# A change to a kernel

A Trainium2 kernel in Tile for eight cores. Each change is traced through the code before it is run; then its result is given, and at the end why.

## The inputs

From the reference program:

~~~python
D_MODEL = 1024
BATCH = 1
SEQ = 256
DEPTH = 2
N_A_LAYERS = DEPTH // 2
N_B_LAYERS = DEPTH - N_A_LAYERS
EPS = 1e-6
GLA_HEADS = 4
GLA_QK_TOT = D_MODEL // 2
GLA_V_TOT = D_MODEL
GLA_DK = GLA_QK_TOT // GLA_HEADS
GLA_DV = GLA_V_TOT // GLA_HEADS
GLA_GATE_RANK = 16
GLA_TAU = 16.0
GLA_CHUNK = 64
GLA_SPLITS = [GLA_QK_TOT, 2 * GLA_QK_TOT, 2 * GLA_QK_TOT + GLA_V_TOT, 2 * GLA_QK_TOT + 2 * GLA_V_TOT]
GLA_IN_TOT = 2 * GLA_QK_TOT + 2 * GLA_V_TOT + GLA_GATE_RANK
FOX_HD = 64
FOX_HEADS = D_MODEL // FOX_HD
FOX_BLOCK = 128
KV_SPLITS = [D_MODEL, 2 * D_MODEL]
KV_TOT = 2 * D_MODEL + FOX_HEADS
PEER_HEADS = 8
PEER_KEYS = 128
PEER_N = PEER_KEYS * PEER_KEYS
PEER_TOPK = 16
PEER_DHALF = 128
PEER_DQ = 2 * PEER_DHALF
PEER_CHUNK = 128
kernel_name = "yoco_gla_fox_peer_hybrid"
_drawn_inputs = setup_float32
def setup_float32(seed: int = 0) -> dict:
    key = jax.random.key(0)
    ks = jax.random.split(key, 20)
    f32 = jnp.float32
    D = D_MODEL
    nrm = lambda k, shp, sc: jax.random.normal(k, shp, f32) * sc
    return {
        'x': nrm(ks[0], (BATCH, SEQ, D), 1.0),
        'norm_mix': 1.0 + nrm(ks[1], (DEPTH, D), 0.02),
        'norm_ffn': 1.0 + nrm(ks[2], (DEPTH, D), 0.02),
        'gla_w_in': nrm(ks[3], (N_A_LAYERS, D, GLA_IN_TOT), D ** -0.5),
        'gla_w_g2': nrm(ks[4], (N_A_LAYERS, GLA_GATE_RANK, GLA_QK_TOT), GLA_GATE_RANK ** -0.5),
        'gla_b_g': nrm(ks[5], (N_A_LAYERS, GLA_QK_TOT), 0.5),
        'gla_norm_o': 1.0 + nrm(ks[6], (N_A_LAYERS, GLA_V_TOT), 0.02),
        'gla_w_o': nrm(ks[7], (N_A_LAYERS, GLA_V_TOT, D), 0.5 * GLA_V_TOT ** -0.5),
        'kv_norm': 1.0 + nrm(ks[8], (D,), 0.02),
        'kv_w': nrm(ks[9], (D, KV_TOT), D ** -0.5),
        'fox_b_f': jax.random.uniform(ks[10], (FOX_HEADS,), f32, 1.0, 4.0),
        'fox_w_q': nrm(ks[11], (N_B_LAYERS, D, D), D ** -0.5),
        'fox_w_o': nrm(ks[12], (N_B_LAYERS, D, D), 0.5 * D ** -0.5),
        'peer_w_q': nrm(ks[13], (DEPTH, D, PEER_HEADS * PEER_DQ), D ** -0.5),
        'peer_sub_keys': nrm(ks[14], (DEPTH, PEER_HEADS, 2, PEER_KEYS, PEER_DHALF), PEER_DHALF ** -0.5),
        'peer_u': nrm(ks[15], (DEPTH, PEER_N, D), D ** -0.5),
        'peer_v': nrm(ks[16], (DEPTH, PEER_N, D), PEER_HEADS ** -0.5),
        'norm_final': 1.0 + nrm(ks[17], (D,), 0.02),
    }
def setup_float32(seed=0):
    import zlib
    import numpy as np
    out = dict(_drawn_inputs(seed))
    spreads = {}
    factors = {'kv_norm': 4.488, 'norm_final': 2.874}
    for name, (base, spread) in spreads.items():
        noise = np.random.default_rng([zlib.crc32(name.encode()), seed]).standard_normal(out[name].shape)
        drawn = base * np.exp(spread * noise) if base else spread * noise
        out[name] = __import__('jax').numpy.asarray(drawn.astype(out[name].dtype))
    for name, factor in factors.items():
        out[name] = (out[name] * factor).astype(out[name].dtype)
    return out
def setup_inputs():
    return {k: jnp.asarray(v).astype(jnp.bfloat16) for k, v in setup_float32(0).items()}
~~~

## The kernel

This version passes the check below. Parts that the changes do not touch are left out, as marked.

~~~python
from contextlib import ExitStack
from concourse import mybir
import concourse.bass as bass
BF = mybir.dt.bfloat16
F32 = mybir.dt.float32
HF = mybir.dt.float16
I32 = mybir.dt.int32
ALU = mybir.AluOpType
AF = mybir.ActivationFunctionType
AX = mybir.AxisListType
GROUP = [list(range(8))]
SP = ("core_a", "core_b", "hbm")
HEAD = ("core_a", "core_b")
EPS = 1e-6
LOGEXP = "natural_log_exp_and_others"
GELU = "gelu_and_others"
DEPTH = 3
def input_shard_spec():
    return {
        "peer_u": (None, SP, None),
        "peer_v": (None, SP, None),
        "peer_w_q": (None, None, SP),
        "peer_sub_keys": (None, SP, None, None, None),
        "gla_w_g2": (None, None, HEAD),
        "gla_b_g": (None, HEAD),
        "gla_norm_o": (None, SP),
        "gla_w_o": (None, None, SP),
        "fox_w_o": (None, None, SP),
        "fox_w_q": (None, None, SP),
        "fox_b_f": (SP,),
    }
SWITCH = 6.0
PE_COL, PE_TICK, PE_BUSY = 0.00052, 3.413, 3060
LOOK = 0.5
class Op:
    def __init__(self, eng, cost, run, reads, writes, seq, table=None):
        self.eng, self.cost, self.run, self.seq, self.table = eng, cost, run, seq, table
        self.reads, self.writes = reads, writes
        self.deps, self.succs, self.gates = set(), set(), []
        self.extra = 0.0
        self.result = None
        self.alts = None
        self.xfer, self.paced = 0.0, False
def region(ap):
    t, dims = ap.tensor, [list(d) for d in ap.ap]
    size = mybir.dt.size(ap.dtype)
    pitch = dims[0][0]
    if pitch <= 0:
        return (t.name, 0, 1 << 30, 0, 128)
    lo = (ap.offset % pitch) * size
    span = sum((n - 1) * st for st, n in dims[1:] if st > 0)
    p0 = ap.offset // pitch
    return (t.name, lo, lo + (span + 1) * size, p0, p0 + dims[0][1])
def overlap(a, b):
    return a[1] < b[2] and b[1] < a[2] and a[3] < b[4] and b[3] < a[4]
class Recorder:
    ENGINES = {"tensor": "PE", "vector": "DVE", "scalar": "ACT", "gpsimd": "Pool", "sync": "SP"}
    LAT = 0.2
    def __init__(self, tc):
        self.tc, self.real, self.ops, self.open = tc, tc.nc, [], None
        self.tiles = {}
        for attr, name in self.ENGINES.items():
            setattr(self, attr, Proxy(self, attr, name))
    def tile(self, t, tag, bufs):
        self.tiles[t.name] = (tag, bufs)
        return t
    def add(self, eng, cost, run, reads, writes, table=None, extra=0.0, gates=()):
        op = Op(eng, cost, run, reads, writes, len(self.ops), table)
        op.extra, op.gates = extra, list(gates)
        if self.open is not None:
            self.open.append(op)
        else:
            self.ops.append(op)
        return op
    def group(self):
        return Group(self)
    def after(self, op, *earlier):
        op.gates += [e for e in earlier if e is not None]
    def either(self, make):
        keep, self.open = self.open, []
        make("DVE")
        make("ACT")
        (a, b), self.open = self.open, keep
        op = self.add("DVE", a.cost, a.run, a.reads, a.writes)
        op.alts = {"DVE": (a.cost, a.run), "ACT": (b.cost, b.run)}
        return op
    def link(self):
        last = {}
# ... lines 89 to 102 left out
    def schedule(self):
# ... lines 104 to 120 left out
        for op in self.ops:
            op.ready = 0.0
            if not waiting[op] and op.eng != "SP":
                for e in op.alts or (op.eng,):
                    avail[e].append(op)
        order, table, spi = [], "E", 0
        columns, flying, wire = {}, [], 0.0
        def start_of(op):
            at = op.ready
            need = {}
            for t in tiles_of[op]:
                if t not in held:
                    need.setdefault(self.tiles[t][0], []).append(t)
            for tag, ts in need.items():
                if len(free[tag]) < len(ts):
                    return None
                at = max(at, sorted(free[tag])[len(ts) - 1])
            return at
        while len(order) < len(self.ops):
            best = None
            for e in engines:
                if e == "SP":
                    cand = [sp[spi]] if spi < len(sp) and not waiting[sp[spi]] else []
                else:
                    cand = avail[e]
# ... lines 146 to 203 left out
            for x in op.succs:
                x.ready = max(x.ready, done + (self.LAT if x.eng != op.eng else 0.07))
                waiting[x] -= 1
                if not waiting[x] and x.eng != "SP":
                    for e in x.alts or (x.eng,):
                        avail[e].append(x)
        order.sort(key=lambda op: (op.start, op.seq))
        return order
    def issue(self):
        E = mybir.EngineType
        order = self.schedule()
        with self.tc.manual_schedule(engines={E.PE, E.Activation, E.DVE, E.Pool, E.SP}):
            for op in order:
                if op.load:
                    self.real.scalar.preload_act_table_set(LOGEXP if op.load == "E" else GELU)
                op.result = op.run()
class Group:
    def __init__(self, rec):
        self.rec = rec
    def __enter__(self):
        self.rec.open = []
        return self
    def __exit__(self, *exc):
        parts, self.rec.open = self.rec.open, None
        reads = sum((p.reads for p in parts), [])
        writes = sum((p.writes for p in parts), [])
        self.op = self.rec.add(parts[0].eng, sum(p.cost for p in parts), lambda: [p.run() for p in parts][-1], reads, writes)
class Proxy:
    def __init__(self, rec, attr, name):
        self.rec, self.attr, self.name = rec, attr, name
    def __getattr__(self, method):
        eng = getattr(self.rec.real, self.attr)
        def call(*args, **kw):
            out = kw["out"] if "out" in kw else args[0]
            outs = [out] + ([kw["accum_out"]] if kw.get("accum_out") is not None else [])
            ins = [a for a in list(args) + list(kw.values()) if isinstance(a, bass.AP) and not any(a is o for o in outs)]
            func = next((a for a in args if isinstance(a, AF)), None)
            table = "E" if func in (AF.Exp, AF.Ln) else "G" if func in (AF.Gelu, AF.Tanh) else None
            return self.rec.add(self.name, cost_of(self.name, method, out, ins), lambda: getattr(eng, method)(*args, **kw), [region(a) for a in ins], [region(o) for o in outs], table)
        return call
def cost_of(eng, method, out, ins):
# ... lines 245 to 255 left out
    if eng == "Pool":
        return 0.5 if n == 1 else 0.08 + 0.0014 * n
    if method in ("tensor_scalar", "tensor_copy") and n > 128 and mybir.dt.size(out.dtype) == 2 and all(mybir.dt.size(a.dtype) == 2 for a in wide):
        return 0.12 + n * 0.00053
    if method == "reciprocal":
        return 0.07 + 0.006 * n
    if method == "tensor_tensor_scan":
        return 0.07 + 0.0021 * n
    return 0.06 + n * (0.00053 if half and n > 128 else 0.00105)
def in_psum(ap):
    return "PS" in str(ap.space)
class Kernel:
    def __init__(self, tc, ins, out, ctx):
        self.tc, self.nc, self.ins, self.out = tc, Recorder(tc), ins, out
        self.cst = ctx.enter_context(tc.sbuf_pool(name="cst", bufs=1))
        self.wts = ctx.enter_context(tc.sbuf_pool(name="wts", bufs=1))
        self.act = ctx.enter_context(tc.sbuf_pool(name="act", bufs=1))
        self.ps = ctx.enter_context(tc.psum_pool(name="ps", bufs=1))
        self.bulk, self.gate, self.paced, self.pe_last, self.block = [], None, False, None, {}
        self.res, self.ht, self.w, self.gr, self.bs, self.rb, self.rc, self.rx, self.og, self.hnp = [{} for _ in range(10)]
    def bank(self, name):
        return self.nc.tile(self.ps.tile([128, 512], F32, name=name, tag="bank", bufs=6), "bank", 6)
    def tbank(self, name, dt=HF):
        return self.nc.tile(self.ps.tile([128, 1024], dt, name=name, tag="tbank", bufs=2), "tbank", 2)
    def sb(self, shape, dt, name, tag=None, bufs=None):
        return self.nc.tile(self.act.tile(shape, dt, name=name, tag=tag or name, bufs=bufs), tag or name, bufs or 1)
    def t5(self, name, shape=None, dt=F32):
        return self.sb(shape or [128, 128], dt, name, tag="t5", bufs=16)
    def copy(self, dst, src, scale=None):
        def make(eng):
            if eng == "ACT":
                self.nc.scalar.activation(dst, src, AF.Copy, **({} if scale is None else {"scale": scale}))
            elif scale is None:
                self.nc.vector.tensor_copy(dst, src)
            else:
                self.nc.vector.tensor_scalar(dst, src, scale, None, ALU.mult)
        return self.nc.either(make)
    def open_block(self, name):
        blk = {"out": {}, "slot": {}}
        for hf in range(2):
            for kind in ("a0", "a1", "a2"):
                blk["out"][kind, hf] = self.sb([128, 8, 128], HF, f"{name}{kind}{hf}", tag="ag", bufs=8)
            blk["out"]["rx", hf] = self.sb([128, 3, 16], HF, f"{name}rx{hf}", tag="rx", bufs=2)
            blk["out"]["gr", hf] = self.sb([128, 8, 16, 16], HF, f"{name}gr{hf}", tag="gr", bufs=2)
            blk["out"]["vr", hf] = self.sb([128, 8, 128], HF, f"{name}vr{hf}", tag="vr", bufs=2)
        outs = [t[:] for t in blk["out"].values()]
        blk["slot"] = {k: i for i, k in enumerate(blk["out"])}
        def run():
            blk["cm"] = self.tc.collective(replica_groups=GROUP, shared_outs=outs, sems=len(outs))
            blk["cc"] = blk["cm"].__enter__()
        blk["open"] = self.nc.add("Pool", 0.3, run, [], [region(o) for o in outs], extra=1.5)
        self.nc.after(blk["open"], *self.block.get("sent", {}).values())
        blk["sent"], blk["left"] = {}, len(outs)
        self.block = blk
    def exchange(self, kind, hf, in_, **kw):
        blk = self.block
        out = blk["out"][kind, hf]
        def run():
            cc = blk["cc"]
            sem = cc.sems[blk["slot"][kind, hf]]
            inc = cc.remote_dma_broadcast_einops(out[:], in_, remote_sem=sem, **kw)
            cc.wait_inc(sem, inc, acquire=[out[:]])
            blk["left"] -= 1
            if not blk["left"]:
                blk["cm"].__exit__(None, None, None)
        src = region(in_)
        op = self.nc.add("Pool", 0.2, run, [src], [region(out[:])], extra=1.2 + 0.75 * (src[2] - src[1]) * (8 if "repeat" in kw else 1) / 2048)
        self.nc.after(op, blk["open"])
        if hf:
            self.nc.after(op, blk["sent"][kind, 0])
        blk["sent"][kind, hf] = op
        return out
    def gather(self, kind, src, hf):
        return self.exchange(kind, hf, src, repeat="R p f -> S p R f")
    def setup(self):
        nc, cst = self.nc, self.cst
        g = nc.gpsimd
        self.ident = cst.tile([128, 128], BF, name="ident")
        g.memset(self.ident[:], 1.0)
        g.affine_select(out=self.ident[:], in_=self.ident[:], pattern=[[-1, 128]], compare_op=ALU.is_equal, fill=0.0, base=0, channel_multiplier=1)
        self.ident16 = cst.tile([128, 128], HF, name="ident16")
        nc.vector.tensor_copy(self.ident16[:], self.ident[:])
        self.identf = cst.tile([128, 128], F32, name="identf")
        nc.vector.tensor_copy(self.identf[:], self.ident[:])
        self.ones16 = cst.tile([128, 128], HF, name="ones16")
        nc.vector.memset(self.ones16[:], 1.0)
        self.onesb = cst.tile([128, 1], BF, name="onesb")
        nc.vector.memset(self.onesb[:], 1.0 / 1024)
        self.onesf = cst.tile([128, 128], F32, name="onesf")
        nc.vector.memset(self.onesf[:], 1.0)
        self.mhalf = cst.tile([128, 1], F32, name="mhalf")
        nc.vector.memset(self.mhalf[:], -0.5)
        self.eps = cst.tile([128, 1], F32, name="eps")
        nc.vector.memset(self.eps[:], EPS)
        self.m01 = cst.tile([128, 128], BF, name="m01")
        g.memset(self.m01[:], 1.0)
        g.affine_select(out=self.m01[:], in_=self.m01[:], pattern=[[1, 128]], compare_op=ALU.is_ge, fill=0.0, base=0, channel_multiplier=-1)
        self.mneg = cst.tile([128, 128], BF, name="mneg")
        g.memset(self.mneg[:], 0.0)
        g.affine_select(out=self.mneg[:], in_=self.mneg[:], pattern=[[-1, 128]], compare_op=ALU.is_ge, fill=-1e30, base=0, channel_multiplier=1)
        self.iota_i = cst.tile([128, 256], I32, name="iota_i")
        g.iota(self.iota_i[:], pattern=[[0, 2], [1, 128]], base=0, channel_multiplier=0)
        self.iota_b = cst.tile([128, 128, 8], HF, name="iota_b")
        g.iota(self.iota_b[:], pattern=[[1, 128], [0, 8]], base=0, channel_multiplier=0, allow_small_or_imprecise_dtypes=True)
        self.sel = cst.tile([2, 2, 128], BF, name="sel")
        g.memset(self.sel[:], 1.0)
        g.affine_select(out=self.sel[:], in_=self.sel[:], pattern=[[-1, 2], [0, 128]], compare_op=ALU.is_equal, fill=0.0, base=0, channel_multiplier=1)
    def load(self, shape, src, name, pool=None, eng=None, tag=None, bufs=None, slow=False):
        pool = pool or self.wts
        t = self.nc.tile(pool.tile(shape, BF, name=name, tag=tag or name, bufs=bufs), tag or name, bufs or 1)
        self.dma(t[:], src, slow)
        return t
    def dma(self, dst, src, slow=False):
        r = region(dst)
        size = (r[2] - r[1]) * (r[4] - r[3])
        gates, self.gate = ([self.gate] if self.gate is not None else []), None
        paced = self.paced
        def run():
            inst = self.nc.real.sync.dma_start(out=dst, in_=src)
            info = mybir.DependencyInfo(mybir.DependencyClass.Sync, mybir.DependencyReason.DATA)
            for g in gates:
                self.tc.add_manual_dep(inst.ins, g.result.ins.name, info, reason="gate")
            if paced and len(self.bulk) >= DEPTH:
                self.tc.add_manual_dep(inst.ins, self.bulk[-DEPTH].ins.name, info, reason="pace")
            self.bulk.append(inst)
            return inst
        op = self.nc.add("SP", 0.37, run, [], [r], extra=2.0, gates=gates)
        op.xfer = size / (180e3 if slow else 330e3)
        op.paced = paced
    def kp(self, ap):
        return ap.rearrange("(k p) e -> p k e", p=128)
    def load_first(self):
        nc, ins = self.nc, self.ins
        xr = ins["x"][0].rearrange("(t p) d -> p t d", p=128)
        self.x = [self.load([128, 1024], xr[:, t, :], f"x{t}", pool=self.act, tag="big2", bufs=6) for t in range(2)]
        self.nr = [self.cst.tile([n, 128], BF, name=f"nrow{i}") for i, n in enumerate((16, 26))]
        self.dma(self.nr[0][:], ins["norm_mix"].rearrange("l (k p) -> (l k) p", p=128))
# ... lines 393 to 396 left out
        self.wl = self.load([128, 8, 16], self.kp(w[:, 3072:3088]), "wl")
        self.wk = self.load([128, 8, 128], self.kp(w[:, bass.ds(hd * 128 + 512, 128)]), "wk", slow=True)
        self.wg2 = self.load([16, 128], ins["gla_w_g2"][0], "wg2")
        self.wq = self.load([128, 8, 128], self.kp(w[:, bass.ds(hd * 128, 128)]), "wq", slow=True)
        self.dma(self.nr[1][24:25, :], ins["gla_b_g"][:, :])
        self.dma(self.nr[1][25:26, :], ins["gla_norm_o"][:, :])
        self.dma(self.nr[1][0:16, :], ins["norm_ffn"].rearrange("l (k p) -> (l k) p", p=128))
        self.dma(self.nr[1][16:24, :], ins["kv_norm"].rearrange("(k p) -> k p", p=128))
        self.wv = self.wts.tile([128, 8, 2, 128], BF, name="wv")
        self.dma(self.wv[:, :, 0, :], self.kp(w[:, bass.ds(pid * 128 + 1024, 128)]))
        self.dma(self.wv[:, :, 1, :], self.kp(w[:, bass.ds(hd * 512 + 1152 - pid * 128, 128)]))
        self.wr = self.load([128, 8, 128], self.kp(w[:, bass.ds(pid * 128 + 2048, 128)]), "wr", slow=True)
        self.u, self.v, self.wpq, self.sk, self.kt, self.wq16 = {}, {}, {}, {}, {}, {}
        self.u[0], self.v[0] = [], []
        self.paced = True
        self.load_u(0, range(4))
        self.xsl = self.load([128, 2, 128], xr[:, :, bass.ds(pid * 128, 128)], "xsl", pool=self.act)
        self.wo = {0: self.load([128, 8, 128], self.kp(ins["gla_w_o"][0]), "wo0", slow=True)}
        self.load_u(0, range(4, 8))
        self.load_route(0)
        self.load_u(0, range(8, 16))
    def load_second(self):
        nc, ins, pid = self.nc, self.ins, self.pid
        kv = ins["kv_w"]
        self.u[1], self.v[1] = [], []
        self.ff = self.load([128, 8, 2], self.kp(kv[:, bass.ds(pid * 2 + 2048, 2)]), "ff")
        self.fk = self.load([128, 8, 128], self.kp(kv[:, bass.ds(pid * 128, 128)]), "fk", slow=True, tag="wk")
        self.fq = self.load([128, 8, 128], self.kp(ins["fox_w_q"][0]), "fq", slow=True, tag="wq")
        self.fv = self.load([128, 8, 128], self.kp(kv[:, bass.ds(pid * 128 + 1024, 128)]), "fv", slow=True, tag="wr")
        bf = self.cst.tile([2, 1], BF, name="bf")
        self.dma(bf[:], ins["fox_b_f"].rearrange("(e o) -> e o", o=1))
        self.bff = self.cst.tile([2, 1], F32, name="bff")
        nc.vector.tensor_copy(self.bff[:], bf[:])
        self.wo[1] = self.load([128, 8, 128], self.kp(ins["fox_w_o"][0]), "wo1", slow=True, tag="wo0")
        self.gfin = self.cst.tile([128, 1024], BF, name="gfin")
        self.dma(self.gfin[:], ins["norm_final"][:].partition_broadcast(128))
        self.load_route(1)
        self.load_u(1, range(16))
    def load_u(self, layer, which):
        u = self.ins["peer_u"][layer].rearrange("(i p) d -> p i d", p=128)
        self.u[layer] += [self.load([128, 1024], u[:, i, :], f"u{layer}_{i}", tag="uv", bufs=22) for i in which]
    def load_v(self, layer):
        v = self.ins["peer_v"][layer].rearrange("(i p) d -> p i d", p=128)
        self.v[layer] = [self.load([128, 1024], v[:, i, :], f"v{layer}_{i}", tag="uv", bufs=22) for i in range(16)]
    def load_route(self, layer):
        self.wpq[layer] = self.load([128, 8, 256], self.kp(self.ins["peer_w_q"][layer]), f"wpq{layer}", tag="wpq", bufs=1)
        self.sk[layer] = self.load([128, 2, 128], self.ins["peer_sub_keys"][layer, 0].rearrange("c n d -> n c d"), f"sk{layer}", tag="sk", bufs=2)
    def prep_norms(self):
        self.nv = self.cst.tile([128, 42], BF, name="nv")
        self.nvf = self.cst.tile([128, 42], F32, name="nvf")
        for i, (lo, n) in enumerate(((0, 16), (16, 26))):
            tb = self.nc.tile(self.ps.tile([128, 1024], BF, name=f"tnv{i}", tag="bank", bufs=6), "bank", 6)
            self.nc.tensor.transpose(tb[:, 0:n], self.nr[i][:], self.ident[0:n, 0:n])
            self.nc.vector.tensor_copy(self.nv[:, lo:lo + n], tb[:, 0:n])
            self.nc.vector.tensor_copy(self.nvf[:, lo:lo + n], tb[:, 0:n])
    def fold(self, w, gi):
        n = w.shape[2]
        out = w[:].bitcast(HF)
        self.nc.gpsimd.tensor_tensor(out, w[:], self.nv[:, gi:gi + 8].unsqueeze(2).to_broadcast([128, 8, n]), ALU.mult)
        return out
    def prep_u(self, layer, gi):
        nc = self.nc
        ut = self.wts.tile([128, 8, 2048], HF, name=f"ut{layer}", tag="ut")
        self.ut = ut
        for q in range(2):
            for k in range(8):
                tb = self.tbank(f"tu{layer}_{q}_{k}", BF)
                with nc.group():
                  for e in range(8):
                    i = 8 * q + e
                    nc.tensor.transpose(tb[:, 128 * e:128 * e + 128], self.u[layer][i][:, 128 * k:128 * k + 128], self.ident[:])
                dst, g = ut[:, k, 1024 * q:1024 * q + 1024], self.nvf[:, gi + k:gi + k + 1]
                self.copy(dst, tb[:], g)
    def fold16(self, w, gi):
        out = w[:].bitcast(HF)
        for k in range(8):
            self.copy(out[:, k, :], w[:, k, :], self.nvf[:, gi + k:gi + k + 1])
        return out
    def prep_keys(self, layer):
        nc = self.nc
        tb = self.tbank(f"tk{layer}", BF)
        for c in range(2):
            nc.tensor.transpose(tb[:, 128 * c:128 * c + 128], self.sk[layer][:, c, :], self.ident[:])
        kt = self.sb([128, 2, 128], BF, f"kt{layer}", tag="kt", bufs=2)
        self.copy(kt[:].rearrange("p c n -> p (c n)"), tb[:, 0:256])
        self.kt[layer] = kt
    def proj(self, ps, w, h):
        with self.nc.group():
            for k in range(8):
                self.nc.tensor.matmul(ps, lhsT=w(k), rhs=h[:, k, :], start=k == 0, stop=k == 7)
    def stats(self, ht, name, key):
        nc = self.nc
        sq = self.sb([128, 8, 128], BF, "sq" + name, tag="big2", bufs=6)
        nc.scalar.activation(sq[:], ht[:], AF.Square)
        pn = self.bank("pn" + name)
        with nc.group():
          for k in range(8):
            nc.tensor.matmul(pn[:, 128:129], lhsT=sq[:, k, :], rhs=self.onesb[:], start=k == 0, stop=k == 7)
        v = self.sb([128, 1], F32, "rv" + name, tag="rv", bufs=2)
        rc = self.sb([128, 1], F32, "rc" + name, tag="rc", bufs=4)
        nc.scalar.activation(v[:], pn[:, 128:129], AF.Identity, bias=self.eps[:])
        nc.gpsimd.tensor_tensor(rc[:], v[:], self.mhalf[:], ALU.pow)
        self.rc[key] = rc
        dg = self.sb([128, 128], HF, "dg" + name, tag="dg", bufs=2)
        nc.vector.tensor_scalar(dg[:], self.ident16[:], rc[:], None, ALU.mult)
        nc.tensor.matmul(pn[:, 0:128], lhsT=self.ones16[:], rhs=dg[:], start=True, stop=True)
        rb = self.sb([128, 128], HF, "rb" + name, tag="rb", bufs=3)
        self.copy(rb[:], pn[:, 0:128])
        self.rb[key] = rb
    def input_norm(self):
        nc = self.nc
        ss = self.sb([128, 2], F32, "ss_x")
        rs = self.sb([128, 2], F32, "rs_x")
        raw, hns = [], []
# ... lines 511 to 516 left out
            hr = self.sb([128, 8, 128], HF, f"hr{t}", tag="big2", bufs=6)
            nc.vector.tensor_tensor(hr[:], tb[:].rearrange("p (k t) -> p k t", k=8), g, ALU.mult)
            raw.append(hr)
            junk = self.sb([128, 1024], BF, f"junk{t}", tag="big2", bufs=6)
# ... lines 521 to 530 left out
            hn = self.sb([128, 8, 128], HF, f"hn0_{t}", tag="big2", bufs=6)
# ... lines 532 to 534 left out
    def input_res(self):
        nc = self.nc
        tb = self.tbank("txs", BF)
        for t in range(2):
            nc.tensor.transpose(tb[:, 128 * t:128 * t + 128], self.xsl[:, t, :], self.ident[:])
            self.res[t] = self.sb([128, 128], F32, f"res0_{t}", tag="res", bufs=4)
            nc.vector.tensor_copy(self.res[t][:], tb[:, 128 * t:128 * t + 128])
    def gla(self, raw, hns):
        nc = self.nc
        V, S, PE = nc.vector, nc.scalar, nc.tensor
# ... lines 545 to 601 left out
        po = [self.bank(f"po{h}") for h in R2]
# ... lines 603 to 622 left out
            ob = self.sb([128, 128], HF, f"ob{h}", tag="ob", bufs=4)
            V.tensor_tensor(ob[:], sr[h][:], ro[h][:], ALU.mult)
            self.og[h] = self.gather("a0", ob[:], h)
    def out_proj(self, og, layer, hf):
        pw = self.bank(f"pw{layer}{hf}")
        self.proj(pw[:, 0:128], lambda k: self.wo[layer][:, k, :], og)
        self.ht[hf] = self.add_residual(pw[:, 0:128], f"m{layer}{hf}", hf)
    def add_residual(self, ps, name, hf, gather=True):
        nc = self.nc
        res = self.sb([128, 128], F32, "res" + name, tag="res", bufs=4)
        hb = self.sb([128, 128], HF, "hb" + name, tag="hb", bufs=3)
        self.last_hb = nc.vector.tensor_tensor(hb[:], ps, self.res[hf][:], ALU.add)
        nc.vector.tensor_tensor(res[:], ps, self.res[hf][:], ALU.add)
        self.res[hf] = res
        if not gather:
            return hb
        return self.gather("a1" if name[0] == "m" else "a2", hb[:], hf)
    def route(self, layer, hf, ht):
        nc = self.nc
        V, S = nc.vector, nc.scalar
        n = f"{layer}{hf}"
        T = lambda shape, dt, name: self.sb(shape, dt, name + n, tag="r" + name, bufs=2)
# ... lines 645 to 673 left out
        def pairs(o, a, b):
            yield o[:, 0:16], a[:, 0:1].to_broadcast([128, 16]), b
            yield o[:, 16:31], a[:, 1:16], b[:, 0:1].to_broadcast([128, 15])
            for lo, na, nb, at in ((1, 3, 7, 31), (4, 4, 2, 52)):
                yield o[:, at:at + na * nb].rearrange("p (a b) -> p a b", a=na), a[:, lo:lo + na].unsqueeze(2).to_broadcast([128, na, nb]), b[:, 1:1 + nb].unsqueeze(1).to_broadcast([128, na, nb])
# ... lines 679 to 692 left out
    def gates(self, layer, hf):
        nc = self.nc
        V, S = nc.vector, nc.scalar
        n = f"{layer}{hf}"
        T = lambda shape, dt, name: self.sb(shape, dt, name + n, tag="r" + name, bufs=2)
# ... lines 698 to 709 left out
        z = T([128, 1], F32, "z")
        V.tensor_scalar(dd[:], th[:], -1.0, 1.0, ALU.mult, ALU.add)
        V.reciprocal(dd[:], dd[:])
        V.scalar_tensor_tensor(ge[:], th[:], 1.0, dd[:], ALU.add, ALU.mult, accum_out=z[:])
        V.reciprocal(z[:], z[:])
        V.tensor_scalar(rt[:, 2, :], ge[:], z[:], None, ALU.mult)
        tr = self.tbank("trt" + n)
        nc.tensor.transpose(tr[0:48, 0:128], rt[:].rearrange("p q k -> p (q k)"), self.ident16[:])
        rs = T([48, 128], HF, "rs")
        self.copy(rs[:], tr[0:48, 0:128])
        self.rx[hf] = self.exchange("rx", hf, rs[:], rearrange="R (q k) (S t) -> S (R k) q t", sizes={"q": 3, "k": 16, "S": 8, "R": 8})
    def gate_matrix(self, layer, hf):
        nc = self.nc
        V, S = nc.vector, nc.scalar
# ... lines 724 to 726 left out
        for q in range(2):
            sl = slice(8 * q, 8 * q + 8)
            bc = lambda r: rx[:, r, sl].unsqueeze(1).to_broadcast([128, 128, 8])
            jo = self.sb([128, 128, 8], HF, f"jo{n}{q}", tag="jo", bufs=3)
            io = self.sb([128, 128, 8], HF, f"io{n}{q}", tag="io", bufs=3)
            V.tensor_tensor(io[:], self.iota_b[:], bc(0), ALU.is_equal)
            V.tensor_tensor(jo[:], self.iota_b[:], bc(1), ALU.is_equal)
            V.tensor_tensor(io[:], io[:], bc(2), ALU.mult)
            for b in range(2):
                pg = self.bank(f"pg{n}_{q}{b}")
                with nc.group():
                  for tt in range(4):
                    t = 4 * b + tt
                    nc.tensor.matmul(pg[:, 128 * tt:128 * tt + 128], lhsT=jo[:, :, t], rhs=io[:, :, t], start=True, stop=True)
                t0 = 8 * q + 4 * b
                self.copy(gs[:, :, :, t0:t0 + 4].rearrange("p s i t -> p t s i"), pg[:].rearrange("p (t s i) -> p t s i", t=4, s=8))
        self.gr[hf] = self.exchange("gr", hf, gs[:], rearrange="R p S i t -> S p R i t")
    def normed(self, layer, hf):
        self.hnp[hf] = self.sb([128, 8, 128], HF, f"hnp{layer}{hf}", tag="hnp", bufs=2)
        self.nc.vector.tensor_tensor(self.hnp[hf][:], self.ht[hf][:], self.rb[hf][:].unsqueeze(1).to_broadcast([128, 8, 128]), ALU.mult)
    def hidden(self, layer, hf):
        w = self.sb([128, 16, 128], HF, f"w{layer}{hf}", tag="w", bufs=2)
        self.w[hf] = w
        nc = self.nc
        for b in range(4):
            ph = self.bank(f"ph{layer}{hf}_{b}")
            for e in range(4):
                i = 4 * b + e
                self.proj(ph[:, 128 * e:128 * e + 128], lambda k: self.ut[:, k, 128 * i:128 * i + 128], self.hnp[hf])
                nc.after(nc.ops[-1], self.pe_last)
                self.pe_last = nc.ops[-1]
            self.nc.scalar.activation(w[:, 4 * b:4 * b + 4, :].rearrange("p a b -> p (a b)"), ph[:], AF.Gelu)
    def experts_out(self, layer, hf):
        nc = self.nc
        gr = self.gr[hf]
        w = self.w[hf]
        for q in range(4):
            wv = w[:, 4 * q:4 * q + 4, :].rearrange("p i (r t) -> p r i t", r=8)
            nc.vector.tensor_tensor(wv, wv, gr[:, :, 4 * q:4 * q + 4, :], ALU.mult)
        po = [self.bank(f"pvo{layer}{hf}_{b}") for b in range(2)]
        for i in range(16):
            with nc.group() as grp:
              for b in range(2):
                nc.tensor.matmul(po[b][:], lhsT=w[:, i, :], rhs=self.v[layer][i][:, 512 * b:512 * b + 512], start=i == 0, stop=i == 15)
            nc.after(grp.op, self.pe_last)
            self.pe_last = grp.op
        vo = self.sb([128, 8, 128], HF, f"vo{layer}{hf}", tag="big2", bufs=6)
        for b in range(2):
            self.copy(vo[:, 4 * b:4 * b + 4, :].rearrange("p a b -> p (a b)"), po[b][:])
        vr = self.exchange("vr", hf, vo[:], rearrange="R p S f -> S p R f")
        pr = self.bank(f"prs{layer}{hf}")
        with nc.group():
            for r in range(8):
                if layer == 0:
                    nc.tensor.matmul(pr[:, 0:128], lhsT=vr[:, r, :], rhs=self.ident16[:], start=r == 0, stop=r == 7)
                else:
                    nc.tensor.matmul(pr[:, 0:128], lhsT=self.ident16[:], rhs=vr[:, r, :], start=r == 0, stop=False)
            if layer:
                nc.tensor.matmul(pr[:, 0:128], lhsT=self.res[hf][:], rhs=self.identf[:], start=False, stop=True)
        if layer == 0:
            self.ht[hf] = self.add_residual(pr[:, 0:128], f"p{layer}{hf}", hf)
        else:
            ft = self.sb([128, 128], HF, f"ft{hf}", tag="ob", bufs=4)
            nc.vector.tensor_copy(ft[:], pr[:, 0:128])
            self.ht[hf] = self.gather("a2", ft[:], hf)
    def fox(self, hf, ht):
        nc = self.nc
        V, S = nc.vector, nc.scalar
        n = str(hf)
        self.stats(ht, "f" + n, hf)
        pf = self.bank("pf" + n)
        self.proj(pf[0:2, 384:512], lambda k: self.ff[:, k, :], ht)
        self.proj(pf[:, 0:128], lambda k: self.fk[:, k, :], ht)
        self.proj(pf[:, 128:256], lambda k: self.fq[:, k, :], ht)
        rb, rc = self.rb[hf], self.rc[hf]
        with nc.group():
          for k in range(8):
            nc.tensor.matmul(pf[:, 256:384], lhsT=ht[:, k, :], rhs=self.fv[:, k, :], start=k == 0, stop=k == 7)
        z, az, mz, c = [self.t5(x + n, [2, 128]) for x in ("fz", "faz", "fmz", "fc")]
        V.tensor_tensor(z[:], pf[0:2, 384:512], rb[0:2, :], ALU.mult)
        S.activation(az[:], z[:], AF.Abs, bias=self.bff[:])
        V.tensor_scalar(mz[:], z[:], self.bff[:], 0.0, ALU.add, ALU.min)
        S.activation(az[:], az[:], AF.Exp, scale=-1.0)
        S.activation(az[:], az[:], AF.Ln, bias=1.0)
        if hf == 0:
            self.fch = self.sb([2, 256], BF, "fch")
            self.fcl = self.sb([2, 256], BF, "fcl")
            self.fkb = self.sb([128, 256], HF, "fkb")
            self.fvb = self.sb([128, 2, 128], HF, "fvb")
            self.fcl_last = self.sb([2, 1], F32, "fclast")
        kb, vb, ch, cl = self.fkb, self.fvb, self.fch, self.fcl
        sl = slice(128 * hf, 128 * hf + 128)
        V.tensor_tensor_scan(c[:], mz[:], az[:], self.fcl_last[:] if hf else 0.0, ALU.add, ALU.subtract)
        if hf == 0:
            V.tensor_copy(self.fcl_last[:], c[:, 127:128])
        V.tensor_scalar(ch[:, sl], c[:], -1.0, None, ALU.mult)
        V.scalar_tensor_tensor(cl[:, sl], c[:], -1.0, ch[:, sl], ALU.mult, ALU.subtract)
        qb = self.sb([128, 128], HF, "fqb" + n, tag="fqb", bufs=2)
        V.tensor_tensor(kb[:, sl], pf[:, 0:128], rb[:], ALU.mult)
        V.scalar_tensor_tensor(qb[:], pf[:, 128:256], 0.125, rb[:], ALU.mult, ALU.mult)
        S.activation(vb[:, hf, :], pf[:, 256:384], AF.Copy, scale=rc[:])
        nk = 128 * (hf + 1)
        mx = self.sb([128, 2], F32, "fmx" + n, tag="fmx", bufs=2)
        s = [self.bank(f"fs{n}{h}")[:, 0:nk] for h in range(2)]
        for h in range(2):
            d = s[h]
            r = slice(64 * h, 64 * h + 64)
            with nc.group():
                nc.tensor.matmul(d, lhsT=qb[r, :], rhs=kb[r, 0:nk], start=True, stop=False)
                nc.tensor.matmul(d, lhsT=self.sel[:, h, :], rhs=ch[:, 0:nk], start=False, stop=False)
                nc.tensor.matmul(d, lhsT=self.sel[:, h, :], rhs=cl[:, 0:nk], start=False, stop=False)
                nc.tensor.matmul(d[:, nk - 128:nk], lhsT=self.ident[:], rhs=self.mneg[:], start=False, stop=True)
        for h in range(2):
            V.tensor_reduce(mx[:, h:h + 1], s[h], axis=AX.X, op=ALU.max)
        V.tensor_scalar(mx[:], mx[:], -1.0, None, ALU.mult)
        p = self.sb([128, 2, nk], HF, "fp" + n)
        sm = self.sb([128, 2], F32, "fsm" + n, tag="fsm", bufs=2)
        for h in range(2):
            S.activation(p[:, h, :], s[h], AF.Exp, bias=mx[:, h:h + 1], accum_out=sm[:, h:h + 1])
        V.reciprocal(sm[:], sm[:])
        tb = self.tbank("ftb" + n)
        pT = self.sb([128, 2, nk], HF, "fpT" + n)
        for h in range(2):
            V.tensor_scalar(p[:, h, :], p[:, h, :], sm[:, h:h + 1], None, ALU.mult)
            for b in range(hf + 1):
                nc.tensor.transpose(tb[:, nk * h + 128 * b:nk * h + 128 * b + 128], p[:, h, 128 * b:128 * b + 128], self.ident16[:])
        V.tensor_copy(pT[:].rearrange("p a b -> p (a b)"), tb[:, 0:2 * nk])
        po = self.bank("fpo" + n)
        for h in range(2):
            with nc.group():
              for b in range(hf + 1):
                nc.tensor.matmul(po[64 * h:64 * h + 64, 0:128], lhsT=vb[:, b, 64 * h:64 * h + 64], rhs=pT[:, h, 128 * b:128 * b + 128], start=b == 0, stop=b == hf)
        ob = self.sb([128, 128], HF, "fob" + n, tag="ob", bufs=4)
        V.tensor_copy(ob[:], po[:, 0:128])
        self.og[hf] = self.gather("a0", ob[:], hf)
    def store(self, dst, src):
        self.nc.add("SP", 0.4, lambda: self.nc.real.sync.dma_start(out=dst, in_=src), [region(src)], [], extra=2.0)
    def final(self, hf):
        nc = self.nc
        n = str(hf)
        fa = self.ht[hf]
        ss = self.sb([128, 2], F32, "ss_f" + n)
        junk = self.sb([128, 8, 128], BF, "junkf" + n, tag="big2", bufs=6)
        nc.scalar.activation(junk[:], fa[:], AF.Square, scale=1.0 / 32, accum_out=ss[:, 0:1])
        nc.vector.tensor_scalar(ss[:, 0:1], ss[:, 0:1], EPS, None, ALU.add)
        nc.gpsimd.tensor_tensor(ss[:, 1:2], ss[:, 0:1], self.mhalf[:], ALU.pow)
        o = self.sb([128, 1024], BF, "ofin" + n, tag="big2", bufs=6)
        for h in range(2):
            sl = slice(512 * h, 512 * h + 512)
            nc.vector.scalar_tensor_tensor(o[:, sl], fa[:].rearrange("p r d -> p (r d)")[:, sl], ss[:, 1:2], self.gfin[:, sl], ALU.mult, ALU.mult)
            self.store(self.out[0, 128 * hf:128 * hf + 128, sl], o[:, sl])
    def peer(self, layer):
        for hf in range(2):
            self.stats(self.ht[hf], f"p{layer}{hf}", hf)
            self.route(layer, hf, self.ht[hf])
            self.normed(layer, hf)
            self.gates(layer, hf)
        self.pe_last = None
        for hf in range(2):
            self.gate_matrix(layer, hf)
        for hf in range(2):
            self.hidden(layer, hf)
        for hf in range(2):
            self.experts_out(layer, hf)
    def run(self):
        nc = self.nc
        nc.real.scalar.preload_act_table_set(LOGEXP)
        self.load_first()
        self.setup()
        self.open_block("l0")
        self.prep_norms()
        self.gla(*self.input_norm())
        self.input_res()
        self.wq16[0] = self.fold16(self.wpq[0], 16)
        self.prep_keys(0)
        self.prep_u(0, 16)
        for hf in range(2):
            self.out_proj(self.og[hf], 0, hf)
        self.gate = self.last_hb
        self.load_v(0)
        self.load_second()
        self.peer(0)
        self.ff = self.fold(self.ff, 32)
        self.fk = self.fold16(self.fk, 32)
        self.fq = self.fold16(self.fq, 8)
        self.fv = self.fold16(self.fv, 32)
        self.wq16[1] = self.fold16(self.wpq[1], 24)
        self.prep_keys(1)
        self.prep_u(1, 24)
        self.open_block("l1")
        for hf in range(2):
            self.fox(hf, self.ht[hf])
        for hf in range(2):
            self.out_proj(self.og[hf], 1, hf)
        self.gate = self.last_hb
        self.load_v(1)
        self.peer(1)
        for hf in range(2):
            self.final(hf)
        nc.issue()
def kernel(tc, ins, outs):
    with ExitStack() as ctx:
        Kernel(tc, ins, outs[0], ctx).run()
~~~

## The check

Each version is built for the chip and then run in the instruction-level simulator with its race detector on. The run must end, and the outputs must be finite and agree with the reference within bounds. A version can fail by a data race, a semaphore race, a deadlock, NaN or inf, wrong values, a read of memory that it has not written, or a refusal by the build. The simulator fills memory that was never written with NaN and refuses most reads of bytes that still belong to an earlier tile. Tile gives a tile its slot at its first write; tiles of one tag take their slots in the order in which the code first writes them, while other ready work may be reordered; a deadlock over slots is found when the kernel is built.

## Change 1, to the kernel above

~~~diff
--- before.py
+++ after.py
@@ -28,6 +28,7 @@
         "fox_w_o": (None, None, SP),
         "fox_w_q": (None, None, SP),
         "fox_b_f": (SP,),
+        "norm_final": (SP,),
     }
 SWITCH = 6.0
 PE_COL, PE_TICK, PE_BUSY = 0.00052, 3.413, 3060
@@ -294,10 +295,15 @@
         blk = {"out": {}, "slot": {}}
         for hf in range(2):
             for kind in ("a0", "a1", "a2"):
-                blk["out"][kind, hf] = self.sb([128, 8, 128], HF, f"{name}{kind}{hf}", tag="ag", bufs=8)
+                if (name, kind) == ("l1", "a2"):
+                    blk["out"][kind, hf] = self.sb([128, 8, 130], HF, f"{name}{kind}{hf}", tag="fa", bufs=2)
+                else:
+                    blk["out"][kind, hf] = self.sb([128, 8, 128], HF, f"{name}{kind}{hf}", tag="ag", bufs=6)
             blk["out"]["rx", hf] = self.sb([128, 3, 16], HF, f"{name}rx{hf}", tag="rx", bufs=2)
             blk["out"]["gr", hf] = self.sb([128, 8, 16, 16], HF, f"{name}gr{hf}", tag="gr", bufs=2)
-            blk["out"]["vr", hf] = self.sb([128, 8, 128], HF, f"{name}vr{hf}", tag="vr", bufs=2)
+        blk["out"]["vr", 0] = self.sb([128, 8, 128], HF, f"{name}vr0", tag="vr0")
+        blk["out"]["vr", 1] = self.sb([128, 8, 64], HF, f"{name}vr1", tag="vr1")
+        blk["out"]["vs", 1] = self.sb([128, 8, 64], HF, f"{name}vs1", tag="vs1")
         outs = [t[:] for t in blk["out"].values()]
         blk["slot"] = {k: i for i, k in enumerate(blk["out"])}
         def run():
@@ -322,7 +328,7 @@
         op = self.nc.add("Pool", 0.2, run, [src], [region(out[:])], extra=1.2 + 0.75 * (src[2] - src[1]) * (8 if "repeat" in kw else 1) / 2048)
         self.nc.after(op, blk["open"])
         if hf:
-            self.nc.after(op, blk["sent"][kind, 0])
+            self.nc.after(op, blk["sent"].get((kind, 0)))
         blk["sent"][kind, hf] = op
         return out
     def gather(self, kind, src, hf):
@@ -428,7 +434,7 @@
         self.bff = self.cst.tile([2, 1], F32, name="bff")
         nc.vector.tensor_copy(self.bff[:], bf[:])
         self.wo[1] = self.load([128, 8, 128], self.kp(ins["fox_w_o"][0]), "wo1", slow=True, tag="wo0")
-        self.gfin = self.cst.tile([128, 1024], BF, name="gfin")
+        self.gfin = self.cst.tile([128, 128], BF, name="gfin")
         self.dma(self.gfin[:], ins["norm_final"][:].partition_broadcast(128))
         self.load_route(1)
         self.load_u(1, range(16))
@@ -454,19 +460,19 @@
         out = w[:].bitcast(HF)
         self.nc.gpsimd.tensor_tensor(out, w[:], self.nv[:, gi:gi + 8].unsqueeze(2).to_broadcast([128, 8, n]), ALU.mult)
         return out
-    def prep_u(self, layer, gi):
-        nc = self.nc
-        ut = self.wts.tile([128, 8, 2048], HF, name=f"ut{layer}", tag="ut")
+    def prep_u(self, layer):
+        nc = self.nc
+        ut = self.wts.tile([128, 8, 2048], BF, name=f"ut{layer}", tag="ut")
         self.ut = ut
-        for q in range(2):
-            for k in range(8):
+        for q in range(4):
+            for k in range(0, 8, 2):
                 tb = self.tbank(f"tu{layer}_{q}_{k}", BF)
                 with nc.group():
-                  for e in range(8):
-                    i = 8 * q + e
-                    nc.tensor.transpose(tb[:, 128 * e:128 * e + 128], self.u[layer][i][:, 128 * k:128 * k + 128], self.ident[:])
-                dst, g = ut[:, k, 1024 * q:1024 * q + 1024], self.nvf[:, gi + k:gi + k + 1]
-                self.copy(dst, tb[:], g)
+                  for kk in range(2):
+                    for e in range(4):
+                      o = 512 * kk + 128 * e
+                      nc.tensor.transpose(tb[:, o:o + 128], self.u[layer][4 * q + e][:, 128 * (k + kk):128 * (k + kk) + 128], self.ident[:])
+                self.copy(ut[:, k:k + 2, 512 * q:512 * q + 512], tb[:].rearrange("p (k e) -> p k e", k=2))
     def fold16(self, w, gi):
         out = w[:].bitcast(HF)
         for k in range(8):
@@ -743,7 +749,10 @@
         self.gr[hf] = self.exchange("gr", hf, gs[:], rearrange="R p S i t -> S p R i t")
     def normed(self, layer, hf):
         self.hnp[hf] = self.sb([128, 8, 128], HF, f"hnp{layer}{hf}", tag="hnp", bufs=2)
-        self.nc.vector.tensor_tensor(self.hnp[hf][:], self.ht[hf][:], self.rb[hf][:].unsqueeze(1).to_broadcast([128, 8, 128]), ALU.mult)
+        hg = self.sb([128, 8, 128], HF, f"hg{layer}{hf}", tag="big2", bufs=6)
+        g = self.nv[:, 16 + 8 * layer:24 + 8 * layer]
+        self.nc.vector.tensor_tensor(hg[:], self.ht[hf][:], g.unsqueeze(2).to_broadcast([128, 8, 128]), ALU.mult)
+        self.nc.vector.tensor_tensor(self.hnp[hf][:], hg[:], self.rb[hf][:].unsqueeze(1).to_broadcast([128, 8, 128]), ALU.mult)
     def hidden(self, layer, hf):
         w = self.sb([128, 16, 128], HF, f"w{layer}{hf}", tag="w", bufs=2)
         self.w[hf] = w
@@ -764,30 +773,50 @@
             wv = w[:, 4 * q:4 * q + 4, :].rearrange("p i (r t) -> p r i t", r=8)
             nc.vector.tensor_tensor(wv, wv, gr[:, :, 4 * q:4 * q + 4, :], ALU.mult)
         po = [self.bank(f"pvo{layer}{hf}_{b}") for b in range(2)]
-        for i in range(16):
-            with nc.group() as grp:
-              for b in range(2):
-                nc.tensor.matmul(po[b][:], lhsT=w[:, i, :], rhs=self.v[layer][i][:, 512 * b:512 * b + 512], start=i == 0, stop=i == 15)
-            nc.after(grp.op, self.pe_last)
-            self.pe_last = grp.op
-        vo = self.sb([128, 8, 128], HF, f"vo{layer}{hf}", tag="big2", bufs=6)
-        for b in range(2):
-            self.copy(vo[:, 4 * b:4 * b + 4, :].rearrange("p a b -> p (a b)"), po[b][:])
-        vr = self.exchange("vr", hf, vo[:], rearrange="R p S f -> S p R f")
+        vo = self.sb([128, 2, 512], HF, f"vo{layer}{hf}", tag="big2", bufs=6)
         pr = self.bank(f"prs{layer}{hf}")
-        with nc.group():
-            for r in range(8):
-                if layer == 0:
-                    nc.tensor.matmul(pr[:, 0:128], lhsT=vr[:, r, :], rhs=self.ident16[:], start=r == 0, stop=r == 7)
-                else:
-                    nc.tensor.matmul(pr[:, 0:128], lhsT=self.ident16[:], rhs=vr[:, r, :], start=r == 0, stop=False)
-            if layer:
-                nc.tensor.matmul(pr[:, 0:128], lhsT=self.res[hf][:], rhs=self.identf[:], start=False, stop=True)
+        def expert(i, b, cols):
+            nc.tensor.matmul(po[b][:], lhsT=w[:, i, :], rhs=cols(self.v[layer][i]), start=i == 0, stop=i == 15)
+        def chain(op):
+            nc.after(op, self.pe_last)
+            self.pe_last = op
+        def total(vr, o, last):
+            with nc.group():
+                for r in range(8):
+                    if layer == 0:
+                        nc.tensor.matmul(o, lhsT=vr[:, r, :], rhs=self.ident16[:], start=r == 0, stop=r == 7)
+                    else:
+                        nc.tensor.matmul(o, lhsT=self.ident16[:], rhs=vr[:, r, :], start=r == 0, stop=False)
+                if layer:
+                    nc.tensor.matmul(o, lhsT=self.res[hf][:], rhs=self.identf[:, last], start=False, stop=True)
+        if hf == 0:
+            for i in range(16):
+                with nc.group() as grp:
+                    for b in range(2):
+                        expert(i, b, lambda v: v[:, 512 * b:512 * b + 512])
+                chain(grp.op)
+            for b in range(2):
+                self.copy(vo[:, b, :], po[b][:])
+            vr = self.exchange("vr", hf, vo[:].rearrange("p b (s f) -> p (b s) f", f=128), rearrange="R p S f -> S p R f")
+            total(vr, pr[:, 0:128], slice(0, 128))
+        else:
+            for b in range(2):
+                for i in range(0, 16, 2):
+                    with nc.group() as grp:
+                        for e in range(2):
+                            expert(i + e, b, lambda v: v[:].rearrange("p (s b f) -> p b s f", b=2, f=64)[:, b])
+                    chain(grp.op)
+                self.copy(vo[:, b, :], po[b][:])
+                vr = self.exchange(("vr", "vs")[b], hf, vo[:, b, :].rearrange("p (s f) -> p s f", f=64), rearrange="R p S f -> S p R f")
+                sl = slice(64 * b, 64 * b + 64)
+                total(vr, pr[sl, 0:128] if layer == 0 else pr[:, sl], sl)
         if layer == 0:
             self.ht[hf] = self.add_residual(pr[:, 0:128], f"p{layer}{hf}", hf)
         else:
-            ft = self.sb([128, 128], HF, f"ft{hf}", tag="ob", bufs=4)
-            nc.vector.tensor_copy(ft[:], pr[:, 0:128])
+            ft = self.sb([128, 130], HF, f"ft{hf}", tag="ft", bufs=2)
+            nc.vector.tensor_tensor(ft[:, 0:128], pr[:, 0:128], self.gfin[:], ALU.mult)
+            junk = self.sb([128, 128], BF, f"jf{hf}", tag="jf", bufs=2)
+            nc.scalar.activation(junk[:], pr[:, 0:128], AF.Square, scale=1.0 / 32, accum_out=ft[:, 128:130].bitcast(F32))
             self.ht[hf] = self.gather("a2", ft[:], hf)
     def fox(self, hf, ht):
         nc = self.nc
@@ -866,15 +895,14 @@
         n = str(hf)
         fa = self.ht[hf]
         ss = self.sb([128, 2], F32, "ss_f" + n)
-        junk = self.sb([128, 8, 128], BF, "junkf" + n, tag="big2", bufs=6)
-        nc.scalar.activation(junk[:], fa[:], AF.Square, scale=1.0 / 32, accum_out=ss[:, 0:1])
+        nc.vector.tensor_reduce(ss[:, 0:1], fa[:, :, 128:130].bitcast(F32).rearrange("p r o -> p (r o)"), axis=AX.X, op=ALU.add)
         nc.vector.tensor_scalar(ss[:, 0:1], ss[:, 0:1], EPS, None, ALU.add)
         nc.gpsimd.tensor_tensor(ss[:, 1:2], ss[:, 0:1], self.mhalf[:], ALU.pow)
-        o = self.sb([128, 1024], BF, "ofin" + n, tag="big2", bufs=6)
+        o = self.sb([128, 8, 128], BF, "ofin" + n, tag="big2", bufs=6)
         for h in range(2):
-            sl = slice(512 * h, 512 * h + 512)
-            nc.vector.scalar_tensor_tensor(o[:, sl], fa[:].rearrange("p r d -> p (r d)")[:, sl], ss[:, 1:2], self.gfin[:, sl], ALU.mult, ALU.mult)
-            self.store(self.out[0, 128 * hf:128 * hf + 128, sl], o[:, sl])
+            r = slice(4 * h, 4 * h + 4)
+            self.copy(o[:, r, :], fa[:, r, 0:128], ss[:, 1:2])
+            self.store(self.out[0, 128 * hf:128 * hf + 128, 512 * h:512 * h + 512], o[:, r, :].rearrange("p r d -> p (r d)"))
     def peer(self, layer):
         for hf in range(2):
             self.stats(self.ht[hf], f"p{layer}{hf}", hf)
@@ -899,7 +927,7 @@
         self.input_res()
         self.wq16[0] = self.fold16(self.wpq[0], 16)
         self.prep_keys(0)
-        self.prep_u(0, 16)
+        self.prep_u(0)
         for hf in range(2):
             self.out_proj(self.og[hf], 0, hf)
         self.gate = self.last_hb
@@ -912,7 +940,7 @@
         self.fv = self.fold16(self.fv, 32)
         self.wq16[1] = self.fold16(self.wpq[1], 24)
         self.prep_keys(1)
-        self.prep_u(1, 24)
+        self.prep_u(1)
         self.open_block("l1")
         for hf in range(2):
             self.fox(hf, self.ht[hf])
~~~

### Trace

1. The diff, in order.
- `input_shard_spec`: `norm_final` is split eight ways, 128 values per core.
- `open_block`: tag "ag" goes from 8 to 6 slots; layer 1's "a2" becomes [128, 8, 130] under tag "fa", 2 slots; "vr" becomes `vr0` [128,8,128], `vr1` and `vs1` [128,8,64].
- `exchange`: the gate on the first half uses `.get`.
- `gfin`: [128, 128].
- `prep_u`: no gain, BF output, four expert quarters, two k per tbank.
- `normed`: gain applied through a new `hg` in tag "big2".
- `experts_out`: half 1 splits by column; `ft` has 130 columns; new `jf`.
- `final`: sums eight carried partial squares, then scales and stores.
- Calls: `prep_u(0)`, `prep_u(1)`.

2. Shard of `norm_final`. `self.dma(self.gfin[:], ins["norm_final"][:].partition_broadcast(128))` now moves 128 values to [128,128]. Its use in layer 1 multiplies `pr[:, 0:128]`, tokens on partitions and this core's 128 model columns along the free dimension. The residual slice uses `pid * 128`, and `fox_w_o` is split by the same `SP`, so the gain columns line up.

3. Semaphores of a block. Outputs: six a-buffers, two rx, two gr, and vr0, vr1, vs1, 13 in all. Exchanges: a0, a1, a2, rx, gr twice each (10), `vr` for half 0, `vr` and `vs` for half 1: 13. `left` reaches 0 on the last and the block closes. Can "vs" meet another's increments? `blk["slot"]["vs", 1]` is an index of its own. `sent.get(("vs", 0))` gives None, which `after` filters.

4. Slots of "ag". Block l0 takes 6. Opening l1 needs 4 (a0 and a1, both halves), while l0's two a2 buffers are still to be read by `fox`. Free then: l0's a0 and a1 for both halves, four, last read by `out_proj` and `peer(0)`. Four are needed and four free, the same exact fit as 6 needed, 8 minus 2 before; `start_of` takes any free slot. "fa" is used only in l1. vr0, vr1 and vs1 of l0 are last read by `total` in layer 0, which precedes a2's sending, already a gate of the opening. No cycle.

5. SBUF growth: ag and fa 12288 + 4160 against 16384; vr 4096 either way; gfin falls 1792; ft and jf add about 1.1 KiB. The sum falls, so space holds.

6. `prep_u`. For q=0, k=0: o = 512*kk + 128*e, tile `u[e]`, columns 128*(0+kk). The copy sends [128,2,512] to `ut[:, 0:2, 0:512]`. Middle q=2, k=4, kk=1, e=3: tile 11, feature block 5, ut column 1024+384 = 128*11. Last q=3, k=6: tile 15, block 7, column 1920. `hidden` reads `128 * i`; correct. The tbank holds 1024 BF, 2 KiB, one bank. `ut` BF with `hnp` HF is the same mix as `wo` with `og`.

7. Can ut1 be written before `hidden(0)` has read ut0? The tag "ut" has one slot and is not registered through `nc.tile`. Formerly the first copy needed u1_0 to u1_7, and 22 "uv" slots minus 16 for v0 leave 6, so u1_7 had to follow `experts_out`. Now q=0 needs only u1_0 to u1_3, which fit beside v0. Timing still stands in between: the SP queue is taken in order (`cand = [sp[spi]]`), so u1 follows 4 MiB of v0 at 330e3 bytes per µs (about 12.7 µs), four slow weights (about 6 µs) and wpq1, whose single slot waits for route(0) to finish with wpq0. `hidden` is ready after `normed`. Its 256 matmuls of 128 columns take about 14 µs at the warm spacing. The margin is modest, and the deciding lines of `link` and `schedule` are left out. This stays a possibility, not a finding.

8. `normed`. `nv` columns: norm_mix 0:16, norm_ffn 16:32, so layer 0 is 16:24 and layer 1 is 24:32, the former `gi`. Element (p, k) is feature 128k+p, as in `ht`. Both inputs start at partition 0, so the two-quadrant hazard does not arise. big2 at this time: hg and sq for two halves, four of six; sq, which produces `rb`, can still get a slot.

9. `experts_out`, half 0: vo [128,2,512] as (b s) f gives [128,8,128] for vr0. Half 1: the view `p (s b f) -> p b s f` selects D = 128s + 64b + f; po[b] holds (s f); vr1 gets [128,8,64]. The lambdas capture b but run at once. The moving operand is [8,64] against a [512] output: equal counts, 512 columns, one bank. Whether the builder also insists on equal dimensions is not in the printed lines.

10. PSUM accumulation in `total`. Layer 0: b=0 writes partitions 0:64, b=1 64:128, with M=64; the Trainium skill's PSUM page makes the zero region bank times written quadrants, so these are independent. Layer 1: columns 0:64 and 64:128 share quadrants; the second start clears the first's bits. Each `total` is one `nc.group`, run whole in PE order, so the first group's ninth matmul has ended its accumulation before the second starts; cleared bits leave data. Values: `identf[:, last]` adds residual^T for just those 64 columns. Right.

11. `pr` is read by VectorE for `ft` and by ScalarE for Square: does it collide? The PSUM page calls even two reads in one bank an error, but Tile orders any same-bank pair from two engines within a tensor.

12. `ft[:, 128:130].bitcast(F32)` lies at byte 256, 4-byte aligned; row 260 bytes is a multiple of 4. ACT writes the accumulator there; VectorE writes 0:128. `exchange` reads 0:260 and both regions overlap it, so it waits on both. The transfer has no cast, so raw fp32 bits survive, though read as HF they may look like NaN; no HF arithmetic touches them.

13. `final`. `fa[:, :, 128:130].bitcast(F32)`: r step 130 HF becomes 65 F32, offset 64, giving [128,8,1], flattened to [128,8]. Eight sums of (pr/32)² make the mean over 1024 before the gain, as required. `copy` reads 0:128 of each r only, and each store covers 512 columns of written `o`.

14. Weighing. No certain fault was met. Remaining doubts: early ut1 (step 7), builder acceptance of the 3-D moving operand and of the strided bitcast. The riskiest new access is the fp32 pair carried in `ft`; it is closed by `region` covering all 260 bytes in `gather("a2", ft[:], hf)`. The forecast is a pass.

Verdict before the run: it passes the check (chance of passing: 73 in 100).

### Result

The version produced NaN or inf.

~~~text
concourse.bass_interp.WorkerFailure: Worker process crashed during simulation: 2 (exit code 1), 3 (exit code 1), 4 (exit code 1)
Worker 2 raised bass_rust.NonfiniteError: ft0_588 has 7 nan elements, 0.042067307692307696%
(The other workers' errors are in this exception's `raised`, and on stderr.)
~~~

## Trying a fix

Worker 2 reports 7 NaN elements in `ft0_588`: 7 of 128 × 130 = 16640 half-precision values is the printed percentage. `ft[:, 128:130].bitcast(F32)` stores an fp32 sum as two 16-bit words; the low word holds arbitrary mantissa bits, and about one in 32 has the half-precision exponent all ones. The columns 0:128 are ordinary products, so the 7 are likely such words. `gather("a2", ft[:], hf)` then reads the row as HF. Step 12 foresaw the patterns but wrongly called them harmless. The change's packed sum set this off. The row has to carry genuine, finite HF numbers: here the sum rounded to HF and the remainder, which also keeps precision. `final` must add both columns instead of reading them as fp32. The shared code mends half 1 too.

~~~diff
--- before.py
+++ after.py
@@ -817,5 +817,8 @@
             nc.vector.tensor_tensor(ft[:, 0:128], pr[:, 0:128], self.gfin[:], ALU.mult)
             junk = self.sb([128, 128], BF, f"jf{hf}", tag="jf", bufs=2)
-            nc.scalar.activation(junk[:], pr[:, 0:128], AF.Square, scale=1.0 / 32, accum_out=ft[:, 128:130].bitcast(F32))
+            qs = self.sb([128, 1], F32, f"qs{hf}", tag="qs", bufs=2)
+            nc.scalar.activation(junk[:], pr[:, 0:128], AF.Square, scale=1.0 / 32, accum_out=qs[:])
+            nc.vector.tensor_copy(ft[:, 128:129], qs[:])
+            nc.vector.tensor_tensor(ft[:, 129:130], qs[:], ft[:, 128:129], ALU.subtract)
             self.ht[hf] = self.gather("a2", ft[:], hf)
     def fox(self, hf, ht):
@@ -896,5 +899,7 @@
         fa = self.ht[hf]
         ss = self.sb([128, 2], F32, "ss_f" + n)
-        nc.vector.tensor_reduce(ss[:, 0:1], fa[:, :, 128:130].bitcast(F32).rearrange("p r o -> p (r o)"), axis=AX.X, op=ALU.add)
+        s8 = self.sb([128, 8], F32, "s8_f" + n)
+        nc.vector.tensor_tensor(s8[:], fa[:, :, 128], fa[:, :, 129], ALU.add)
+        nc.vector.tensor_reduce(ss[:, 0:1], s8[:], axis=AX.X, op=ALU.add)
         nc.vector.tensor_scalar(ss[:, 0:1], ss[:, 0:1], EPS, None, ALU.add)
         nc.gpsimd.tensor_tensor(ss[:, 1:2], ss[:, 0:1], self.mhalf[:], ALU.pow)
~~~

Both carried columns are now finite HF values, and `s8` restores each core's sum in fp32 before the reduction. All 130 columns of `ft` are written before `gather` reads them. The new tiles `qs` and `s8_f` take under 200 bytes per partition, less than the change freed. The run had already reached layer 1's last exchange; only `final`, with its strided reads and copies, is untested. A hidden fault there is the main doubt. Chance of passing: 87 in 100.

The patched version passed the check.

The run passes, so the HF row with the rounded sum and its remainder is accepted; it was not run on a chip. This removes what the check counted, giving up the exact fp32 sum and adding three VectorE operations per half. It only quiets the check: on a chip the packed sum would have arrived intact. The forecast's "had already reached layer 1's last exchange" is false: `ft0` belongs to half 0, and the `a2` exchange of half 1 comes later. Its "only `final`" is therefore too narrow. The code shows no other place to mend.

## Why change 1 failed

The deciding rule is that the bits an exchange of this kernel reads from its source must be finite at the dtype of the view through which it reads them, here HF, since `gather` reads `ft[:]` with no bitcast; it comes from the message, which counts elements at fp16. Before the change `ft` held a plain HF copy of `pr`, and the sum of squares was formed in the F32 tile `ss`. On a chip the packed bytes would travel unaltered, since the exchange has no cast and `final` reads them as F32, so only the checker objects.

The trace in hindsight. Step 12 reached the place and closed it wrongly: "though read as HF they may look like NaN; no HF arithmetic touches them". It assumed, without checking, that such patterns matter only where arithmetic meets them. The check names "NaN or inf" among the ways to fail without confining it to the outputs.

The printed declaration `[128, 130], HF` beside `.bitcast(F32)`, and the read of `ft[:]` by `gather` with no bitcast, with 128 rows of effectively random low halves, predicts about 4 fp16 words with an all-ones exponent per half and core, nearly all of them NaN patterns. Over eight cores and two halves a clean run was very unlikely.

Step 14 then called this same access "closed by `region` covering all 260 bytes". That settles ordering and coverage, not bit patterns. It listed the strided bitcast only as a builder doubt.

The possible early write of `ut1` in step 7 is untouched by the patch, and the patched version passed. The sums in steps 5, 6 and 10 recount correctly; `ft` and `jf` take 1032 bytes per partition, or 1088 when each slot is padded to 32 bytes, which is the 1.1 KiB of step 5.

To carry over. When a change packs an fp32 value into a tile declared fp16 through a bitcast, check whether an instruction or a DMA reads its halves through an fp16 view, where they can be NaN or inf patterns, because this simulator tests the source of an exchange like this one in the dtype of the view through which it is read. Carrying the value as an fp16 number and its fp16 remainder is safe while the value stays within fp16's range.
